# Two-layer trunk: adaptive norms, attention/SSD/pool mixer and gated feed-forward network

A Trainium2 kernel in Tile, and a series of changes to it. Each change is traced through the code, then its result is given.

The kernel runs two layers over 1024 tokens with the feature dimension on partitions; each layer has a mixer (attention, state-space scan, pooling) and a gated feed-forward part. Most weight products split both operands into a high and a low part (`wcast`, `hl`) and add three products in PSUM. The up projection of the feed-forward part handles 22 units by a seven-product block scheme: `X` collects `B11`, `T2`, `T3` and `T4` with copies taken between them, `V` collects `T1` and `B22`, and `V1` holds `B21`. Operands other than `B11` and `B21` are made step by step by the generator `others`, weights come through `wr` buffers prepared per unit, and results go to `G` and `U`, then through `finish` to `act_d` in DRAM. Dependencies between tiles order all engines, and each tag of a pool has a fixed number of buffers, given at a tile's first write.

## The kernel

This version passes the check below. Parts that the changes do not touch are left out, as marked.

~~~python
import math
from contextlib import ExitStack
import concourse.bass as bass
import concourse.tile as tile
from concourse import mybir
from concourse._compat import with_exitstack
F32 = mybir.dt.float32
F32R = mybir.dt.float32r
I32 = mybir.dt.int32
AF = mybir.ActivationFunctionType
ALU = mybir.AluOpType
PSUM = bass.MemoryType.PSUM
T = 1024
D = 1024
L = 2
EPS = 1e-6
NFF = 22
GROUPS = (4, 4, 4, 4, 2, 4)
ORDER = ("a1 A1 B0 a1 A1 C0 a3 A1 a2 A2 X0 A2 a3 A1 a1 X1 A1 a2 b1 z0 b2 s1 A1 B1 A1 b1 s1 b2 s1 A1 s1 b2 z1 "
         "s1 A1 b1 s3 b4 C1 A2 s1 A1 X3 A1 X2 A3 u0 m1 t1 A2 m1 t1 A1 t1 u1 A1 z2 p0 p1 o t1 z3 t2 x q1 t2 y "
         "q3 n1 v0 q3 n1 q1 v1")
START = "x0 x1 c0 h0 w0 S0 S1 C0 R0 R1 H0 X0 M0 c1 h1 w1 C1 H1 N1"
WP4 = 8 * 132
RING = ("ex",) * 6 + ("pm", "pt") * 2 + ("xd", "bc", "th") * 2
CUTS = ((0, 512, 1024), (0, 512, 1024), (0, 512, 768, 1024))
_COLS = [("n1g", 8), ("n2g", 8), ("adab", 48), ("cw", 32), ("cb", 8), ("sng", 4), ("psc", 2),
         ("dsk", 4), ("dtb", 8), ("alog", 8)]
_OFF = {}
_n = 0
for _k, _w in _COLS:
    _OFF[_k] = _n
    _n += _w
NPAR = _n
CH_B = (4, 8)
CH_C = (5, 9)
CH_XS = (6, 7, 10, 11)
CH_Z = (12, 13, 14, 15)
CH_U = (16, 17)
@with_exitstack
def tile_trunk(ctx, tc, xT_d, c_d, ck_d, adas_d, pos_d, par_d, pff_d, fg_d, adaw_d, win_d, wv_d, poolw_d, wout_d, up_d, down2_d, down_d,
# ... lines 41 to 45 left out
    const = ctx.enter_context(tc.tile_pool(name="const", bufs=1))
    hp = ctx.enter_context(tc.tile_pool(name="hp", bufs=16))
    iop = ctx.enter_context(tc.tile_pool(name="iop", bufs=16))
    p4p = ctx.enter_context(tc.tile_pool(name="p4p", bufs=3))
    p2p = ctx.enter_context(tc.tile_pool(name="p2p", bufs=3))
    rawp = ctx.enter_context(tc.tile_pool(name="rawp", bufs=2))
    whp = ctx.enter_context(tc.tile_pool(name="whp", bufs=4))
    wlp = ctx.enter_context(tc.tile_pool(name="wlp", bufs=4))
    smp = ctx.enter_context(tc.tile_pool(name="smp", bufs=2))
    psA = ctx.enter_context(tc.tile_pool(name="psA", bufs=2, space=PSUM))
    psB = ctx.enter_context(tc.tile_pool(name="psB", bufs=4, space=PSUM))
    drp = ctx.enter_context(tc.tile_pool(name="drp", bufs=1, space=bass.MemoryType.DRAM))
    nosync = mybir.DependencyInfo(mybir.DependencyClass.NoSync, mybir.DependencyReason.DATA)
    def after(ins, dep, info=nosync):
        if dep is not None:
            tc.add_manual_dep(ins.ins, dep.ins.name, info, reason="order of the phases")
        return ins
    def ht(name):
        return hp.tile([128, T], F32R, tag="h", name=name)
    def io(name, dt=F32):
        return iop.tile([128, T], dt, tag="io", name=name)
    def p4(name, dt=F32, n=T):
        return p4p.tile([128, WP4], dt, tag="p4", name=name)[:, 0:n]
    def p2(name, tag, bufs):
        return p2p.tile([128, 512], F32, tag=tag, name=name, bufs=bufs)
    def pa(name):
        return psA.tile([128, T], F32, tag="pa", name=name)
    def pb(name, tag):
        return psB.tile([128, 512], F32, tag=tag, name=name, bufs=2 if tag == "ps" else 1)
    def sm(name, n, tag=None, bufs=None):
        return smp.tile([128, n], F32, tag=tag or name, name=name, bufs=bufs or 1)
    HALF = (slice(0, 512), slice(512, 1024))
    PARTS = [[slice(a, b) for a, b in zip(p, p[1:])] for p in CUTS]
    ident = const.tile([128, 128], F32, name="ident")
    tri = const.tile([128, 128], F32, name="tri")
    ones = const.tile([128, 128], F32, name="ones")
    neg = const.tile([128, 512], F32, name="neg")
    crow = const.tile([128, 40], F32, name="crow")
    fg = const.tile([128, 8], F32, name="fg")
    eps = const.tile([128, 1], F32, name="eps")
    cact = const.tile([128, D], F32, name="cact")
    ccol = const.tile([128, 8], F32, name="ccol")
    par = [const.tile([128, NPAR], F32, name=f"par{l}") for l in range(L)]
    mod = [const.tile([128, 48], F32, name=f"mod{l}") for l in range(L)]
    mod2 = const.tile([128, 8], F32, name="mod2")
    acol = [const.tile([128, 16], F32, name=f"acol{l}") for l in range(L)]
    nc.gpsimd.memset(ones, 1.0)
    nc.gpsimd.memset(eps, EPS)
    nc.scalar.dma_start(ccol, ck_d)
    nc.scalar.dma_start(cact, c_d.to_broadcast([128, D]))
    nc.scalar.dma_start(par[0], par_d[0])
    nc.scalar.dma_start(ident, cmask_d[0, :, 0:128])
    def P(l, key, i=0, n=1):
        o = _OFF[key] + i
        return par[l][:, o:o + n]
    x = []
    act.activation(ccol, ccol, AF.Silu)
    act.activation(cact, cact, AF.Silu)
    def ada_col(l, j, take=None):
        for i in range(2):
            r = take("araw") if take else rawp.tile([128, 528], F32, tag="raw", name="araw")[:, 0:512]
            nc.sync.dma_start(r, adaw_d[l, j, :, HALF[i]])
            dve.scalar_tensor_tensor(r, r, 1.0, cact[:, HALF[i]], ALU.mult, ALU.mult,
                                     accum_out=mod[l][:, j:j + 1] if i == 0 else mod2[:, j % 8:j % 8 + 1])
        if j % 8 == 7:
            s = slice(j - 7, j + 1)
            dve.tensor_tensor(mod[l][:, s], mod[l][:, s], mod2, op=ALU.add)
            ada_fin(l, j // 8, 0, 8)
    def ada_fin(l, part, k, n):
        s = slice(part * 8 + k, part * 8 + k + n)
        dve.tensor_tensor(mod[l][:, s], mod[l][:, s], P(l, "adab", part * 8 + k, n), op=ALU.add)
        if part in (1, 4):
            w = (0 if part == 1 else 8) + k
            dve.scalar_tensor_tensor(acol[l][:, w:w + n], mod[l][:, s], 1.0,
                                     P(l, "n1g" if part == 1 else "n2g", k, n), ALU.add, ALU.mult)
    def wcast(raw, n):
        hi = whp.tile([128, 528], F32R, tag="wh", name="whi")
        lo = wlp.tile([128, 528], F32R, tag="wl", name="wlo")
        act.copy(hi[:, 0:n], raw)
        dve.tensor_tensor(lo[:, 0:n], raw, hi[:, 0:n].bitcast(F32), op=ALU.subtract)
        return hi, lo
    def wload(src, n):
        return [wcast(wraw(src[:, i * n:(i + 1) * n], n), n) for i in range(2)]
    def vweights(l):
        return wload(wv_d[l, 0], 528) + wload(wv_d[l, 1], 528)
    def table(dep):
        return after(nc.scalar.preload_act_table_set("natural_log_exp_and_others"), dep)
    def rstd_from(ss_ps, n, out, tmp, tab):
        after(act.activation(out, ss_ps, AF.Ln, bias=eps, scale=1.0 / n), tab)
        act.activation(out, out, AF.Exp, scale=-0.5)
        dve.scalar_tensor_tensor(tmp, out, -0.5 / n, out, ALU.mult, ALU.mult)
        dve.scalar_tensor_tensor(tmp, ss_ps, n * EPS, tmp, ALU.add, ALU.mult)
        dve.scalar_tensor_tensor(out, tmp, 1.5, out, ALU.add, ALU.mult)
    def square_add(acc, t, first, eng=dve):
        if first:
            return act.activation(acc, t, AF.Square)
        sq = p2("sq", "nh", 3)[:, 0:acc.shape[-1]]
        r = act.activation(sq, t, AF.Square)
        eng.tensor_tensor(acc, acc, sq, op=ALU.add)
        return r
    def rstd(acc, n, tab):
        w = acc.shape[-1]
        ps = pb("ssps", "pt")[:, 0:w]
        mm(ps, ones, acc, start=True, stop=True)
        rs = p2("rs", "nr", 2)[:, 0:w]
        rstd_from(ps, n, rs, acc, tab)
        return rs
    def rstd_begin(acc, n, tag, tab):
        nb = acc.shape[-1] // 128
        ps = pa("ssps")[:, 0:512] if tag == "pa" else pb("ssps", tag)
        for b in range(nb):
            mm(ps[:, b:b + 1], acc[:, b * 128:(b + 1) * 128], ones[:, 0:1], start=True, stop=True)
        r, t = sm("rcol", 4, bufs=2), sm("rtmp", 4, bufs=2)
        rstd_from(ps[:, 0:nb], n, r[:, 0:nb], t[:, 0:nb], tab)
        return ps, r, nb
    def rstd_spread(ps, r, nb):
        for b in range(nb):
            spread_last[0] = mm(ps[:, b * 128:(b + 1) * 128], r[:, b:b + 1].to_broadcast([128, 128]), ident, start=True, stop=True)
        return ps[:, 0:nb * 128]
    spread_last = [None]
    def modulate(l, which, k, hs, rs, hi, lo):
        t = p2("ht", "nh", 3)[:, 0:rs.shape[-1]]
        dve.scalar_tensor_tensor(t, x[k][:, hs], acol[l][:, which * 8 + k:which * 8 + k + 1], rs, ALU.mult, ALU.mult)
        j = (24 if which else 0) + k
        shc = mod[l][:, j:j + 1]
        act.activation(hi[k][:, hs], t, AF.Identity, bias=shc)
        dve.scalar_tensor_tensor(lo[k][:, hs], t, shc, hi[k][:, hs].bitcast(F32), ALU.add, ALU.subtract)
    def htiles(name):
        t = [(ht(f"{name}h"), ht(f"{name}l")) for _ in range(8)]
        return [a for a, _ in t], [b for _, b in t]
    def gemm(ps, w, hi, lo, s, kk):
        n = len(w)
        for i in range(n):
            (wh, wl), k = w[i], kk[i]
            mm(ps, wh, hi[k][:, s], start=i == 0, stop=False)
            mm(ps, wh, lo[k][:, s], start=False, stop=False)
            mm(ps, wl, hi[k][:, s], start=False, stop=i == n - 1)
    def cols(hi, lo, n):
        return [(hi[:, k * 128:(k + 1) * 128], lo[:, k * 128:(k + 1) * 128]) for k in range(n)]
    def chunk_w(src):
        return [w for hi, lo in wload(src, 512) for w in cols(hi, lo, 4)]
    def proj_half(w, ps, hi, lo, hf):
        gemm(ps[:, HALF[hf]], w, hi, lo, HALF[hf], range(8))
    def proj(src, hi, lo, name, begun=None):
        if begun:
            w, ps = begun
        else:
            w, ps = chunk_w(src), pa(name)
            proj_half(w, ps, hi, lo, 0)
        proj_half(w, ps, hi, lo, 1)
        return ps
    def wspare(raw, p4s):
        if p4s:
            t = p4("wkeep", F32R)
            hi, lo = t[:, 0:512], t[:, 512:1024]
        else:
            hi, lo = [p2p.tile([128, 512], F32R, tag="th", name="wkeep", bufs=2)[:] for _ in range(2)]
        act.copy(hi, raw)
        dve.tensor_tensor(lo, raw, hi.bitcast(F32), op=ALU.subtract)
        return cols(hi, lo, 4)
    def wraw(src, n):
        raw = rawp.tile([128, 528], F32, tag="raw", name="wraw")
        nc.sync.dma_start(raw[:, 0:n], src)
        return raw[:, 0:n]
# ... lines 210 to 284 left out
    posi = smp.tile([128, 64], I32, tag="dtsp", name="posi", bufs=1)
    nc.scalar.dma_start(posi, pos_d)
    trig_d = drp.tile([2, 8, 2, T], F32, name="trig_d")
    rope_d = drp.tile([128, T], F32, name="rope_d")
# ... lines 289 to 292 left out
    x_d = drp.tile([8, 128, T], F32, name="x_d")
    def rope_table(dep):
# ... lines 295 to 300 left out
        MAGIC = 1.5 * 2.0 ** 23
# ... lines 302 to 309 left out
        PI_ = 3.1415925
# ... lines 311 to 319 left out
    def mixer_start(l, hi, lo, wv):
        vs = [io(f"V{i}")[:].rearrange("p (b n) -> p b n", n=256) for i in range(2)]
        return {"l": l, "h": (hi, lo), "w": wv, "V": vs, "dt": sm("dtt", 64)}
# ... lines 323 to 344 left out
    def layer(l, hi, lo, end, st):
# ... lines 346 to 350 left out
        def qkproj(ch):
            ps = proj(win_d[l, ch], hi, lo, f"qk{ch}", st.get(ch))
            q = io(f"qk{ch}")
            act.copy(q, ps)
            qk[ch] = q
        def rope(j):
            R = p4("R")
            at = [(qk[2 * j + i][48:80], 32 * i) for i in range(2)]
            for t, p in at:
                nc.gpsimd.dma_start(R[p:p + 32], t)
                for i in range(2):
                    nc.gpsimd.dma_start(R[64 + p + i:96 + p:2], t[1 - i::2])
            dve.tensor_tensor(R, R, rt, op=ALU.mult)
            dve.tensor_tensor(R[0:64], R[0:64], R[64:128], op=ALU.add)
            for t, p in at:
                nc.gpsimd.dma_start(t, R[p:p + 32])
# ... lines 367 to 387 left out
        VX = io("VX")
        vx = VX[:].rearrange("p (r n) -> p r n", r=4)
        v_d = drp.tile([T, 256], F32, name=f"v_d{l}")
# ... lines 391 to 395 left out
        def vdiag(j):
            VY = io("VY")
            vy = VY[:].rearrange("p (i r n) -> p i r n", i=2, r=4)
            for hh in range(2):
                pr = slice(64 * hh, 64 * hh + 64)
                nc.gpsimd.memset(vy[pr, :, :, 64 - 64 * hh:128 - 64 * hh], 0.0)
                for i in range(2):
                    src = v_d[512 * i * (1 - hh):512 * i * (1 - hh) + 256].rearrange("(q r) n -> q r n", r=4)
                    c = (2 * j + hh) * 64
                    nc.scalar.dma_start(vy[pr, i, :, 64 * hh:64 * hh + 64], src[:, :, c:c + 64])
            return vy
# ... lines 407 to 436 left out
        acs_d = drp.tile([8, 2, 512], F32, name=f"acs_d{l}")
# ... lines 438 to 463 left out
        def softmax(S, spans, stats, P):
            nm = sm("nm", 4, bufs=3)
            for c, (a, b, m, mx, ls) in enumerate(spans):
                dve.tensor_tensor_reduce(P[:, a:b], S[:, a:b], neg[:, m:m + b - a], 1.0, -3e38, ALU.add, ALU.max, mx)
            nv = nm[:, 0:len(spans)]
            dve.tensor_scalar(nv if len(stats.shape) == 2 else nv.rearrange("p (t h) -> p t h", h=2), stats, -0.125, None,
                              op0=ALU.mult)
            for c, (a, b, m, mx, ls) in enumerate(spans):
                act.activation(P[:, a:b], P[:, a:b], AF.Exp, bias=nm[:, c:c + 1], scale=0.125, accum_out=ls)
        def attention(j):
            qq, kk, ql = stack(j)
            vy = vdiag(j)
            OF, OT, OL = p4("OF", n=WP4), p4("OT", n=WP4), p4("OL", n=WP4)
# ... lines 477 to 482 left out
            for r in range(4):
                S = pb("S", "ps")
                P = p2("P", "pm", 2)
# ... lines 486 to 496 left out
                PT = p2("PT", "pt", 2)
                act.copy(PT, tp)
                O = pb("O", "po")
# ... lines 500 to 507 left out
            o_d = drp.tile([T, 132], F32, name=f"o_d{l}{j}")
# ... lines 509 to 511 left out
            for i in range(8):
                k0, n = max(i - 1, 0) * 128, min(i + 1, 2) * 128
                qs = slice(i * 128, i * 128 + 128)
                S = pb("S", "ps")
                P = p2("P", "pm", 2)
# ... lines 517 to 526 left out
                PT = p2("PT", "pt", 2)
                act.copy(PT[:, 0:2 * n], tp[:, 0:2 * n])
                O = pb("O", "po")
# ... lines 530 to 538 left out
            M = sm("M", 16).rearrange("p (b h) -> p b h", h=2)
            W = sm("W", 32).rearrange("p (i b h) -> p i b h", i=2, h=2)
            Z = sm("Z", 32).rearrange("p (i b h) -> p i b h", i=2, h=2)
# ... lines 542 to 562 left out
        def convsilu(ch, cc, name):
            ps = proj(win_d[l, ch], hi, lo, name)
            acc = io(name)
            act.activation(acc, ps, AF.Identity, bias=cwh[:, 32 + cc:33 + cc], scale=cwh[:, 24 + cc:25 + cc])
            for s in (1, 2, 3):
                w = cwh[:, (3 - s) * 8 + cc:(3 - s) * 8 + cc + 1]
                dve.scalar_tensor_tensor(acc[:, s:T], ps[:, 0:T - s], w, acc[:, s:T], ALU.mult, ALU.add)
            for hf in range(2):
                th = p2("th", "th", 2)
                act.activation(th, acc[:, HALF[hf]], AF.Tanh)
                dve.scalar_tensor_tensor(acc[:, HALF[hf]], th, 1.0, acc[:, HALF[hf]], ALU.add, ALU.mult)
            return acc
        def zsilu(j):
            ps = proj(win_d[l, CH_Z[j]], hi, lo, f"z{j}")
            z = io(f"z{j}")
            for hf in range(2):
                hs = HALF[hf]
                th = p2("th", "th", 2)
                act.activation(th, ps[:, hs], AF.Tanh, scale=0.5)
                dve.scalar_tensor_tensor(z[:, hs], th, 1.0, ps[:, hs], ALU.add, ALU.mult)
            return z
        def ssd_chunk(g, c, Bt, Ct, xs, H):
# ... lines 585 to 591 left out
            cb = smp.tile([128, 256], F32, tag="cb", name="cb", bufs=2)
            dve.tensor_tensor(cb[:, 0:128], pr[:, 0:128], tri, op=ALU.mult)
            act.copy(cb[:, 128:256], pr[:, 128:256])
            xd = smp.tile([128, 2, 4, 64], F32, tag="xd", name="xd", bufs=2)
            p4h = pr[:, 256:512].rearrange("p (h e) -> p h e", h=4)
            dve.tensor_tensor(xd[:, 0], p4h, dt3[:, c, h4].unsqueeze(2).to_broadcast([128, 4, 64]), op=ALU.mult)
            bc = smp.tile([128, 512], F32, tag="bc", name="bc", bufs=2)
            nc.gpsimd.dma_start(bc, acs_d[c, g:g + 1].to_broadcast([128, 512]))
            bc4 = bc[:].rearrange("p (j h n) -> p j h n", j=2, h=2)
            E = p2("E", "nr", 2)
# ... lines 602 to 614 left out
            if c < 7:
                dve.tensor_tensor(xd[:, 1], xd[:, 0], ds3[:, c, h4].unsqueeze(2).to_broadcast([128, 4, 64]), op=ALU.mult)
                st = pb("st", "pt")
                mm(st[:, 0:256], cb[:, 128:256], xd[:, 1].rearrange("p h e -> p (h e)"), start=True, stop=True)
                Hn = smp.tile([128, 256], F32, tag="H", name=f"H{g}", bufs=2)
                if c == 0:
                    act.copy(Hn, st[:, 0:256])
                else:
# ... lines 623 to 625 left out
                    dve.tensor_tensor(Hn, Hn, st[:, 0:256], op=ALU.add)
            Yp = pb("Yp", "po")
            for h in range(4):
                p0 = 64 * (h % 2)
                mm(Yp[p0:p0 + 64, (h // 2) * 128:(h // 2) * 128 + 128], xd[:, 0, h, :],
                             Lm[:, h * 128:(h + 1) * 128], start=True, stop=True)
            if c > 0:
                for j in range(2):
                    mm(Yp[:, 256 + j * 128:384 + j * 128], H[:, j * 128:(j + 1) * 128], Ct[:, cs], start=True, stop=True)
            yo = Yp[:, 0:256]
            if c > 0:
# ... lines 637 to 643 left out
        def ssd_norm(g):
            Y = xs[2 * g:2 * g + 2]
            for j in range(2):
                dve.scalar_tensor_tensor(Y[j], Y[j], 0.5, z[g * 2 + j], ALU.mult, ALU.mult)
            for hf in range(2):
                hs = HALF[hf]
                acc = p2("acc", "nr", 2)[:]
                for j in range(2):
                    sq = square_add(acc, Y[j][:, hs], j == 0)
# ... lines 653 to 655 left out
                yield
        def split(src, h_, l_, halves=(0, 1)):
            for hf in halves:
                act.copy(h_[:, HALF[hf]], src[:, HALF[hf]])
                dve.tensor_tensor(l_[:, HALF[hf]], src[:, HALF[hf]], h_[:, HALF[hf]].bitcast(F32), op=ALU.subtract)
            return h_, l_
        def pool_in(cc):
            ps = proj(win_d[l, CH_U[cc]], hi, lo, f"u{cc}")
            u = io(f"u{cc}")
            act.copy(u, ps)
            return u
        def pool(cc, u):
# ... lines 668 to 670 left out
            def dbl(src, w, p0):
                o = p4("ps1")
                act.copy(o[p0:128, 0:w], src[p0:128, 0:w])
                dve.tensor_tensor(o[p0:128, w:T], src[p0:128, w:T], src[p0:128, 0:T - w], op=ALU.add)
                return o
            if cc == 0:
                res = [(s, 0), (dbl(s, 2, 64), 64)]
            else:
                s = dbl(s, 2, 0)
                s = dbl(s, 4, 0)
                res = [(s, 0), (dbl(s, 8, 64), 64)]
            for gi, (r, p0) in enumerate(res):
                w = (2, 4, 8, 16)[cc * 2 + gi]
                pp = slice(p0, p0 + 64)
                if gi == 0:
                    pd = p4("pd")
                dve.scalar_tensor_tensor(pd[pp], r[pp], 1.0 / w, u[pp], ALU.mult, ALU.subtract)
                e = sm("early", 16)
                dve.tensor_tensor(e[pp], r[pp, 0:16], crow[pp, 8 + cc * 16:24 + cc * 16], op=ALU.mult)
                dve.tensor_tensor(pd[pp, 0:16], e[pp], u[pp, 0:16], op=ALU.subtract)
            h_, l_ = ht("plh"), ht("pll")
            pw = p2("pw", "th", 2)[:, 0:128]
            nc.scalar.dma_start(pw, poolw_d[l, cc])
            for hf in range(2):
                pp_ = pb("plp", "pt")
                mm(pp_, pw, pd[:, HALF[hf]], start=True, stop=True)
                sc = P(l, "psc", cc)
                act.activation(h_[:, HALF[hf]], pp_, AF.Identity, scale=sc)
                dve.scalar_tensor_tensor(l_[:, HALF[hf]], pp_, sc, h_[:, HALF[hf]].bitcast(F32), ALU.mult, ALU.subtract)
            return h_, l_
        todo = [p * 8 + k for p in (2, 4, 3) for k in range(8)] if l == 0 else []
        oT = [None, None]
        Bt, Ct, xs, z, us = [None] * 2, [None] * 2, [None] * 4, [None] * 4, [None] * 2
        def ssd(g):
            H = None
            for c in range(8):
                H = ssd_chunk(g, c, Bt[g], Ct[g], xs[2 * g:2 * g + 2], H)
                yield
        def project(t):
            g, i = int(t[1]), t[0]
            if i == "B":
                Bt[g] = convsilu(CH_B[g], 4 + g, f"B{g}")
            elif i == "C":
                Ct[g] = convsilu(CH_C[g], 6 + g, f"C{g}")
            elif i == "X":
                xs[g] = convsilu(CH_XS[g], g, f"xs{g}")
            elif i == "z":
                z[g] = zsilu(g)
            else:
                us[g] = pool_in(g)
        def take(it, n):
            for _ in range(n):
                next(it, None)
        steps = {"a": attention(0), "b": attention(1), "s": ssd(0), "t": ssd(1), "m": ssd_norm(0), "n": ssd_norm(1)}
        pl, x = [], []
        for t in ORDER.split():
            if t[0] in "BCXzu":
                project(t)
            elif t[0] == "A":
                for _ in range(int(t[1:])):
                    if todo:
                        ada_col(0, todo.pop(0))
            elif t[0] in steps:
                take(steps[t[0]], int(t[1:]))
            elif t == "x":
                for k in range(8):
                    x.append(io(f"xx{l}_{k}"))
                    nc.scalar.dma_start(x[k], x_src[k])
            elif t[0] == "p":
# ... lines 740 to 743 left out
            elif t == "y":
                yh = [io("yh", F32R) for _ in range(4)]
                yl = [io("yl", F32R) for _ in range(2)] + [ht("yl") for _ in range(2)]
                for j in range(2):
                    split(xs[j], yh[j], yl[j])
# ... lines 749 to 752 left out
    def ffn(l, ys, end):
        nonlocal x
        xf_d = drp.tile([8, 128, T], F32, name=f"xf_d{l}")
        act_d = [drp.tile([128, T], F32, name=f"act_d{l}_{f}") for f in range(NFF)]
        H0, H1 = HALF
        dsh = sm("dsh", 4)
        dve.tensor_tensor(dsh, mod[l][:, 28:32], mod[l][:, 24:28], op=ALU.subtract)
        acol2 = lambda k: acol[l][:, 8 + k:9 + k]
        sh2 = lambda k: mod[l][:, 24 + k:25 + k]
        ops = {n: [None] * 4 for n in ("B11", "B21", "B22", "T1", "T2", "T3", "T4")}
        ring = [0]
        def wr(name, dt=F32):
            ring[0] += 1
            t = RING[(ring[0] - 1) % len(RING)]
            return (smp if t in ("xd", "bc") else p2p).tile([128, 512], dt, tag=t, name=name, bufs=RING.count(t))[:]
        def both(t):
            return t[:, H0], t[:, H1]
        def store(k, hs):
            nc.scalar.dma_start(xf_d[k, :, hs], x[k][:, hs])
        def first_half(k, hs, rs):
            t = x[k][:, hs]
            dve.scalar_tensor_tensor(t, t, acol2(k), rs, ALU.mult, ALU.mult)
            n = "B11" if k < 4 else "B21"
            h_, l_ = ops[n][k % 4] = both(ht(n))
            act.activation(h_, t, AF.Identity, bias=sh2(k))
            dve.scalar_tensor_tensor(l_, t, sh2(k), h_.bitcast(F32), ALU.add, ALU.subtract)
        def hl(h_, l_, raw):
            act.copy(h_, raw)
            dve.tensor_tensor(l_, raw, h_.bitcast(F32), op=ALU.subtract)
        def others(rs):
            for k in range(8):
                t = x[k][:, H1]
                dve.scalar_tensor_tensor(t, t, acol2(k), rs, ALU.mult, ALU.mult)
                if k < 4:
                    nc.gpsimd.tensor_tensor(x[k][:, H0], t, x[k][:, H0], op=ALU.subtract)
            t2 = [r[:, h] for r in (p4("T2"), p4("T2")) for h in HALF]
            for j in range(4):
                dve.scalar_tensor_tensor(t2[j], x[j + 4][:, H1], sh2(j + 4), x[j][:, H0], ALU.add, ALU.subtract)
                h24, l24 = ht("T24h"), ht("T24l")
                ops["T2"][j], ops["T4"][j] = zip(both(h24), both(l24))
                hl(*ops["T2"][j], t2[j])
            yield "T2"
            for j in range(4):
                h13, l13 = io("T13h", F32R), io("T13l", F32R)
                ops["T1"][j], ops["T3"][j] = zip(both(h13), both(l13))
                hl(*ops["T1"][j], x[j][:, H0])
            yield "T1"
            for j in range(4):
                t12 = x[j][:, H1]
                dve.scalar_tensor_tensor(t12, x[j + 4][:, H1], dsh[:, j:j + 1], t12, ALU.add, ALU.subtract)
                hl(*ops["T3"][j], t12)
            yield "T3"
            for j in range(4):
                t21 = x[j + 4][:, H0]
                dve.scalar_tensor_tensor(t21, t21, sh2(j + 4), t2[j], ALU.add, ALU.subtract)
                hl(*ops["T4"][j], t21)
            yield "T4"
            for j in range(4):
                t22 = x[j + 4][:, H1]
                h_, l_ = ops["B22"][j] = both(io("B22", F32R))
                act.activation(h_, t22, AF.Identity, bias=sh2(j + 4))
                dve.scalar_tensor_tensor(l_, t22, sh2(j + 4), h_.bitcast(F32), ALU.add, ALU.subtract)
            yield "B22"
        steps, made = [], {"B11", "B21"}
        def second_half(hs, rs):
            steps.append(others(rs))
        def product(ps, raw, name, first, dep=None, w=None):
            while name not in made:
                made.add(next(steps[0]))
            wh, wl = w or wcast(raw, 512)
            for k in range(4):
                c = slice(k * 128, k * 128 + 128)
                h_, l_ = ops[name][k]
                after(mm(ps, wh[:, c], h_, start=first and k == 0, stop=False, skip_group_check=not first), dep)
                mm(ps, wh[:, c], l_, start=False, stop=False, skip_group_check=not first)
                mm(ps, wl[:, c], h_, start=False, stop=k == 3, skip_group_check=not first)
        pas = []
        def chain(f):
            if f % 2 == 0:
                pas.append(pa("px"))
            return pas[-1][:, HALF[f % 2]]
        units = {}
        class Unit:
            pass
        def up_w(name, c, i):
            t = wr(name)
            nc.sync.dma_start(t, up_d[l, c, :, HALF[i]])
            return t
        FIRST = ((0, 0), (0, 1), (1, 0), (1, 1), (2, 0), (3, 0), (2, 1))
        def begin():
            for i, (f, second) in enumerate(FIRST):
                raw, w = wraw(up_d[l, f, :, HALF[second]], 512), None
                if i > 3:
                    w = wr("wkeep", F32R), wr("wkeep", F32R)
                    hl(*w, raw)
                if not second:
                    units.setdefault(f, Unit()).X = chain(f)
                    product(units[f].X, raw, "B11", True, spread_last[0] if i == 3 else None, w)
                else:
                    units[f].V1 = pb("pv", ("ps", "ps", "po")[f])
                    product(units[f].V1, raw, "B21", True, spread_last[0] if i == 3 else None, w)
        def prepare(f):
            u = units.setdefault(f, Unit())
            begun = any(g == f for g, _ in FIRST)
            op = nc.gpsimd.tensor_tensor
            u.A11, u.S3, u.A22 = up_w("A11", f, 0), up_w("A21", NFF + f, 0), up_w("A22", NFF + f, 1)
            u.S1 = wr("S1")
            u.S2 = u.A11 if begun else wr("S2")
            op(u.S1, u.S3, u.A22, op=ALU.add)
            op(u.S3, u.A11, u.S3, op=ALU.subtract)
            op(u.S2, u.S1, u.A11, op=ALU.subtract)
            u.A12 = up_w("A12", f, 1)
            u.S4 = u.A12 if (f, 1) in FIRST else wr("S4")
            op(u.S4, u.A12, u.S2, op=ALU.subtract)
        def evict(t, ps):
            with tc.high_priority():
                act.copy(t, ps)
            return t
        def add(t, ps, s):
            with tc.high_priority():
                dve.tensor_tensor(t, ps, s, op=ALU.add)
        def unit(f):
            if f:
                p = units[f - 1]
            if f < NFF:
                if f > 1:
                    prepare(f)
                u = units[f]
                begun = hasattr(u, "X")
                if not begun:
                    u.X = chain(f)
                    product(u.X, u.A11, "B11", True)
                s1 = evict(p2("s1", "nh", 3), u.X)
            if f:
                product(p.X, p.A22, "T4", False)
                evict(p.U[:, H0], p.X)
            if f < NFF:
                product(u.X, u.S2, "T2", False)
                u.U2 = evict(p2("U2", "nr", 2), u.X)
            last = f == NFF - 1
            if last:
                u.V1 = pb("pv", ("ps", "po")[f % 2])
                product(u.V1, u.A12, "B21", True)
            if f:
                product(p.V, p.S4, "B22", False)
                add(p.G[:, H1], p.V, p.U2)
            if f > 1:
                finish(f - 2)
            if f == NFF:
                return
            u.V = pb("pv", ("pt", "ps", "ps", "pt")[f] if f < 4 else ("ps", "pt")[f % 2])
            if f == 0:
                product(u.V, u.S1, "T1", True)
            product(u.X, u.S3, "T3", False)
            U3 = evict(p2("U3", "nh", 3), u.X)
            if not hasattr(u, "V1"):
                u.V1 = pb("pv", ("ps", "po")[f % 2])
                product(u.V1, u.A12, "B21", True)
            u.G, u.U = io("G"), io("U")
            add(u.G[:, H0], u.V1, s1)
            if f:
                product(u.V, u.S1, "T1", True)
            add(u.U[:, H1], u.V, U3)
        def conv(t, cc, name):
            acc = p4(name)
            act.activation(acc, t, AF.Identity, bias=pff[:, 132 + cc:133 + cc], scale=pff[:, 88 + cc:89 + cc])
            for s in (1, 2):
                dve.scalar_tensor_tensor(acc[:, s:T], t[:, 0:T - s], pff[:, (2 - s) * 44 + cc:(2 - s) * 44 + cc + 1],
                                         acc[:, s:T], ALU.mult, ALU.add)
            return acc
        pff = sm("pff", 176)
        nc.scalar.dma_start(pff, pff_d[l])
        prepare(0)
        prepare(1)
        accum_last(wout_d[l, 1], ys, 16, l, None, PARTS[0], first_half, begin, second_half, store)
        todo = [(0, 40 + k) for k in range(8)] + [(1, p * 8 + k) for p in (1, 0, 2, 4, 3, 5) for k in range(8)] if l == 0 else []
        def ada(n, take=None):
            for _ in range(n):
                if todo:
                    ada_col(*todo.pop(0), take)
        def acts(fs, pool):
            out = []
            for f in fs:
                h_, l_ = pool("ah"), pool("al")
                for hs in HALF:
                    raw = wr("raw")
                    nc.sync.dma_start(raw, act_d[f][:, hs])
                    act.copy(h_[:, hs], raw)
                    dve.tensor_tensor(l_[:, hs], raw, h_[:, hs].bitcast(F32), op=ALU.subtract)
                out.append((h_, l_))
            return out
        si = None
        def finish(f):
            nonlocal si
            p = units.pop(f)
            g = conv(p.G, f, "fg")
            u = conv(p.U, NFF + f, "fu")
            si = act.activation(g, g, AF.Silu)
            dve.tensor_tensor(g, g, u, op=ALU.mult)
            nc.sync.dma_start(act_d[f], g)
        for f in range(NFF + 1):
            if f == NFF:
                m0 = acts(range(GROUPS[0]), ht)
            unit(f)
            if f > 6 and f % 2:
                ada(1)
        finish(NFF - 1)
        x = []
        for k in range(8):
            x.append(io(f"xd{l}_{k}"))
            nc.scalar.dma_start(x[k], xf_d[k])
        f0 = 0
        for g, n in enumerate(GROUPS):
            fs = range(f0, f0 + n)
            f0 += n
            if g == len(GROUPS) - 1:
                accum_last(down_d[l, g - 1], acts(fs, lambda m: io(m, F32R)), 40, l, si, *end)
            else:
                m = acts(fs, ht) if g else m0
                for i, _ in enumerate(accum_group(down_d[l, g] if n == 4 else down2_d[l], m, 40, l)):
                    ada(1 + (n > 2 and i % 2), wr)
    cnt_ = [0]
    def accum(ps, n, hs, gcol, l):
        dve.scalar_tensor_tensor(x[n][:, hs], ps, mod[l][:, gcol + n:gcol + n + 1], x[n][:, hs],
                                 ALU.mult, ALU.add)
    def acc_ps():
        cnt_[0] += 1
        return pb("dn", ("ps", "ps", "po")[cnt_[0] % 3])
    def wquad(src, n, kept, m=4):
        raw = wraw(src[n], m * 128)
        return wspare(raw, n < 7) if kept and n > 3 else cols(*wcast(raw, m * 128), m)
    def accum_group(src, m, gcol, l):
        mh, ml = zip(*m)
        for n in range(8):
            w = wquad(src, n, False, len(m))
            ps = pa("dq")
            for hs in HALF:
                gemm(ps[:, hs], w, mh, ml, hs, range(len(m)))
            dve.scalar_tensor_tensor(x[n], ps, mod[l][:, gcol + n:gcol + n + 1], x[n], ALU.mult, ALU.add)
            yield
    def accum_last(src, m, gcol, l, dep, parts, then, early, rest=None, store=None):
        mh, ml = zip(*m)
        tab = table(dep)
        w, done = [], None
        for hs in parts:
            acc = p2("acc", "nr", 2)[:, 0:hs.stop - hs.start]
            for n in range(8):
                if not done:
                    w.append(wquad(src, n, True))
                elif early:
                    then(n, *done)
                ps = acc_ps()[:, 0:hs.stop - hs.start]
                gemm(ps, w[n], mh, ml, hs, range(4))
                accum(ps, n, hs, gcol, l)
                if store:
                    store(n, hs)
                square_add(acc, x[n][:, hs], n == 0, nc.gpsimd if rest and n < 7 else dve)
                if done and not early:
                    then(n, *done)
            done = hs, rstd_spread(*rstd_begin(acc, D, "pt", tab))
        if early:
            early()
        if rest:
            rest(*done)
        else:
            for n in range(8):
                then(n, *done)
    def final(k, hs, rs):
        t = x[k][:, hs]
        dve.scalar_tensor_tensor(t, t, fg[:, k:k + 1], rs, ALU.mult, ALU.mult)
        nc.sync.dma_start(out_d[k, :, hs], t)
    st = {}
    for l in range(L):
        if l + 1 < L:
            nxt, nst = [], {}
            def mod1(k, hs, rs):
                if not nxt:
                    nxt.extend(htiles("h1"))
                modulate(l + 1, 0, k, hs, rs, *nxt)
            def first_mixer():
                n = l + 1
                nst.update(mixer_start(n, *nxt, vweights(n)))
                vproj(nst, range(4), ("pa", "pa"))
                for ch in range(2):
                    w = [c for i in range(2) for c in wspare(wraw(win_d[n, ch, :, HALF[i]], 512), ch + i < 2)]
                    nst[ch] = (w, pa("qk0"))
                    proj_half(*nst[ch], *nxt, 0)
                for k in range(8):
                    nc.scalar.dma_start(x_d[k], x[k])
# ... lines 1042 to 1045 left out
_OUT = "out_dram"
# ... lines 1047 to 1071 left out
def layout(i):
    import numpy as np
    a = {k: np.asarray(v) for k, v in i.items()}
    con = np.ascontiguousarray
    o = {}
    o["xT"] = con(a["x"][0].T.reshape(8, 128, T))
    o["c"] = con(a["c"])
    o["ck"] = con(a["c"].reshape(8, 128).T)
    o["adas"] = con(a["ada_w"][0][:, 1024:2048].reshape(4, 2, 128, 2, 512).transpose(3, 0, 2, 1, 4)).reshape(8, 128, 1024)
    o["pos"] = con(np.tile(a["positions"].reshape(16, 64), (8, 1)))
    def col(v, n):
        return v.reshape(n, 128).T
    par = np.empty((L, 128, NPAR), np.float32)
    for l in range(L):
        put = lambda k, v: par[l].__setitem__((slice(None), slice(_OFF[k], _OFF[k] + v.shape[1])), v)
        put("n1g", col(a["norm1_g"][l], 8))
        put("n2g", col(a["norm2_g"][l], 8))
        put("adab", col(a["ada_b"][l], 48))
        put("cw", col(a["ssd_conv_w"][l], 32))
        put("cb", col(a["ssd_conv_b"][l], 8))
        put("sng", col(a["ssd_norm_g"][l], 4))
        put("psc", col(a["pool_scale"][l], 2))
        put("dsk", col(np.repeat(a["ssd_d"][l], 64), 4))
        put("dtb", np.broadcast_to(a["ssd_dt_bias"][l], (128, 8)))
        put("alog", np.broadcast_to(a["ssd_a_log"][l], (128, 8)))
    o["par"] = par
    o["pff"] = con(np.stack([np.concatenate([col(a["ffn_conv_w"][l], 132), col(a["ffn_conv_b"][l], 44)], 1) for l in range(L)]))
    o["fg"] = con(col(a["final_g"], 8))
    o["adaw"] = con(a["ada_w"].reshape(L, D, 48, 128).transpose(0, 2, 3, 1))
    w = a["w_in"]
    q0, k0, v0, u0 = 1800, 2056, 2312, 1544
    st = [q0, k0, q0 + 128, k0 + 128, 1024, 1280, 512, 640, 1152, 1408, 768, 896, 0, 128, 256, 384, u0, u0 + 128]
    pair = np.arange(16).reshape(2, 8).T.reshape(16)
    rot = np.concatenate([np.arange(16, 64), pair, 64 + pair, np.arange(80, 128)])
    cols = np.concatenate([s + (rot if i < 4 else np.arange(128)) for i, s in enumerate(st)])
    kn = lambda m, n: m.reshape(L, 8, 128, n, 128).transpose(0, 3, 2, 1, 4)
    o["win"] = con(kn(w[:, :, cols], 18)).reshape(L, 18, 128, 1024)
    vcol = np.concatenate([np.arange(v0, v0 + 256), np.arange(1536, 1544)])
    o["wv"] = con(w[:, :, vcol].reshape(L, 2, 4, 128, 264).transpose(0, 1, 3, 2, 4)).reshape(L, 2, 128, 1056)
    pw = np.zeros((L, 2, 128, 128), np.float32)
    for g in range(4):
        s = slice(64 * (g % 2), 64 * (g % 2) + 64)
        pw[:, g // 2, s, s] = a["pool_w"][:, g]
    o["poolw"] = pw
    four = lambda m, n: con(m.reshape(L, n, 4, 128, 8, 128).transpose(0, 1, 4, 3, 2, 5)).reshape(L, n, 8, 128, 512)
    o["wout"] = con(four(a["w_out"], 2)[:, ::-1])
    o["up"] = con(kn(a["ffn_up"], 44)).reshape(L, 44, 128, 1024)
    dn = a["ffn_down"]
    o["down2"] = con(dn[:, 2048:2304].reshape(L, 2, 128, 8, 128).transpose(0, 3, 2, 1, 4)).reshape(L, 8, 128, 256)
    o["down"] = four(con(np.concatenate([dn[:, 0:2048], dn[:, 2304:]], 1)), 5)
    o["cmask"], o["crow"] = _constants()
    return o
def kernel(**inputs):
    import concourse.bacc as _bacc
    from concourse.bass_utils import run_bass_kernel_spmd as _run
    nc = _bacc.Bacc("TRN2", target_bir_lowering=False, num_devices=1, dynamic_dma_scratch_size=4096)
    arrays, args = {}, []
    for name, v in layout(inputs).items():
        arrays[f"in_{name}"] = v
        args.append(nc.dram_tensor(f"in_{name}", v.shape, mybir.dt.from_np(v.dtype), kind="ExternalInput").ap())
    args.append(nc.dram_tensor(_OUT, (8, 128, T), F32, kind="ExternalOutput").ap())
    with tile.TileContext(nc) as tc:
        tile_trunk(tc, *args)
    r = _run(nc, [arrays], core_ids=[0])
    import numpy as np
    return np.ascontiguousarray(r.results[0][_OUT].reshape(D, T).T)[None]
~~~

## The check

Each version is built for the chip and then run in the instruction-level simulator with its race detector on. The run must end, and the outputs must be finite and agree with the reference within bounds. A version can fail by a data race (a PSUM bank conflict among them), a semaphore race, a deadlock, NaN or inf, wrong values, a read of memory that it has not written, or a refusal by the build. The simulator fills memory that was never written with NaN and refuses most reads of bytes that still belong to an earlier tile. Tile gives a tile its slot at its first write; tiles of one tag take their slots in the order in which the code first writes them, while other ready work may be reordered; a deadlock over slots is found when the kernel is built.

## Change 1, to the kernel above

~~~diff
--- before.py
+++ after.py
@@ -802,6 +802,7 @@
                 dve.scalar_tensor_tensor(t12, x[j + 4][:, H1], dsh[:, j:j + 1], t12, ALU.add, ALU.subtract)
                 hl(*ops["T3"][j], t12)
             yield "T3"
+            b22 = [io("B22", F32R) for _ in range(4)]
             for j in range(4):
                 t21 = x[j + 4][:, H0]
                 dve.scalar_tensor_tensor(t21, t21, sh2(j + 4), t2[j], ALU.add, ALU.subtract)
@@ -809,7 +810,7 @@
             yield "T4"
             for j in range(4):
                 t22 = x[j + 4][:, H1]
-                h_, l_ = ops["B22"][j] = both(io("B22", F32R))
+                h_, l_ = ops["B22"][j] = both(b22[j])
                 act.activation(h_, t22, AF.Identity, bias=sh2(j + 4))
                 dve.scalar_tensor_tensor(l_, t22, sh2(j + 4), h_.bitcast(F32), ALU.add, ALU.subtract)
             yield "B22"
@@ -871,48 +872,73 @@
         def add(t, ps, s):
             with tc.high_priority():
                 dve.tensor_tensor(t, ps, s, op=ALU.add)
-        def unit(f):
-            if f:
-                p = units[f - 1]
-            if f < NFF:
-                if f > 1:
-                    prepare(f)
-                u = units[f]
-                begun = hasattr(u, "X")
-                if not begun:
-                    u.X = chain(f)
-                    product(u.X, u.A11, "B11", True)
-                s1 = evict(p2("s1", "nh", 3), u.X)
-            if f:
-                product(p.X, p.A22, "T4", False)
-                evict(p.U[:, H0], p.X)
-            if f < NFF:
-                product(u.X, u.S2, "T2", False)
-                u.U2 = evict(p2("U2", "nr", 2), u.X)
-            last = f == NFF - 1
-            if last:
-                u.V1 = pb("pv", ("ps", "po")[f % 2])
-                product(u.V1, u.A12, "B21", True)
-            if f:
-                product(p.V, p.S4, "B22", False)
-                add(p.G[:, H1], p.V, p.U2)
-            if f > 1:
-                finish(f - 2)
-            if f == NFF:
-                return
-            u.V = pb("pv", ("pt", "ps", "ps", "pt")[f] if f < 4 else ("ps", "pt")[f % 2])
-            if f == 0:
-                product(u.V, u.S1, "T1", True)
+        def p1(f):
+            u = units[f]
+            if not hasattr(u, "X"):
+                u.X = chain(f)
+                product(u.X, u.A11, "B11", True)
+            u.s1 = evict(p2("s1", "nh", 3), u.X)
+        def p6(f):
+            u = units[f]
+            product(u.X, u.S2, "T2", False)
+            u.U2 = evict(p2("U2", "nr", 2), u.X)
+        def p7(f):
+            u = units[f]
             product(u.X, u.S3, "T3", False)
-            U3 = evict(p2("U3", "nh", 3), u.X)
+            u.U3 = evict(p2("U3", "nh", 3), u.X)
+        def p4_(f):
+            u = units[f]
+            product(u.X, u.A22, "T4", False)
+            evict(u.U[:, H0], u.X)
+        def p2_(f):
+            u = units[f]
             if not hasattr(u, "V1"):
                 u.V1 = pb("pv", ("ps", "po")[f % 2])
                 product(u.V1, u.A12, "B21", True)
+        def p5(f):
+            u = units[f]
+            u.V = pb("pv", ("pt", "ps", "ps", "pt")[f] if f < 4 else ("ps", "pt")[f % 2])
+            product(u.V, u.S1, "T1", True)
             u.G, u.U = io("G"), io("U")
-            add(u.G[:, H0], u.V1, s1)
-            if f:
-                product(u.V, u.S1, "T1", True)
-            add(u.U[:, H1], u.V, U3)
+            add(u.G[:, H0], u.V1, u.s1)
+        def p5_end(f):
+            u = units[f]
+            add(u.U[:, H1], u.V, u.U3)
+        def p3(f):
+            u = units[f]
+            product(u.V, u.S4, "B22", False)
+            add(u.G[:, H1], u.V, u.U2)
+        def unit(f):
+            if f == 0:
+                for g in (0, 1):
+                    p1(g)
+                    p6(g)
+                p5(0)
+                p7(0)
+                p5_end(0)
+                return
+            if f == 1:
+                p7(1)
+                p4_(0)
+                p5(1)
+                p5_end(1)
+                p3(0)
+                return
+            if f < NFF:
+                prepare(f)
+                p1(f)
+            p4_(f - 1)
+            if f < NFF:
+                p6(f)
+            if f == NFF - 1:
+                p2_(f)
+            p3(f - 1)
+            finish(f - 2)
+            if f < NFF:
+                p7(f)
+                p2_(f)
+                p5(f)
+                p5_end(f)
         def conv(t, cc, name):
             acc = p4(name)
             act.activation(acc, t, AF.Identity, bias=pff[:, 132 + cc:133 + cc], scale=pff[:, 88 + cc:89 + cc])
~~~

The change splits `unit` into one helper per product, runs products of units 0 and 1 interleaved at the start, and makes the four `B22` `tile()` calls ahead of the `T4` step. Two things are to be checked: whether the `io` slots suffice for the `G` and `U` of units 0 and 1 plus all `B22` tiles, and whether each `V` gets a PSUM buffer without waiting on itself.

Pool `iop` has 16 buffers. Eight `x` tiles and eight `T13h`/`T13l` tiles fill it; the `T3` step last reads `x[0]` to `x[3]`, which returns 4. A slot is given at the first write, so `b22 = [io("B22", F32R) for _ in range(4)]` reserves nothing. The first writes are `G` and `U` of unit 0, `G` in `p5(1)`, `U` in `p5_end(1)`, and only then, under `p3(0)`, the activation into `B22`. The four earlier tiles take all 4 buffers.

`B22` now needs one of 16. The `T13` tiles serve every unit. `x[4]` to `x[7]` are last read by the `B22` step itself. `G` of unit 0 leaves in `finish(0)`, after `p3(0)` has used `B22`; `U` leaves with `fu`, whose `p4` tile follows `fg`. Unit 1's pair waits for its own `p3`. 8 + 4 + 4 = 16: the circle is closed.

`V` of unit 0 takes `pt`, last read in the `T2` step. Unit 1's takes the `ps` buffer that `p5(0)` frees by adding `V1`. That place holds; the `io` slots deadlock.

Verdict: it deadlocks.

Result: the version deadlocked.

~~~text
DeadlockException: Deadlock detected!
Tile pff_13347 (needed by I-13348, InstDMACopy from kernel.py::950) is waiting for a slot of tag 'pff' (without tag= or offset=, a tile's tag is its name) of pool 'smp' (bufs=1); all of that tag's slots are held by pff_3913.
Tile B22_4627 (needed by I-4681, InstActivation from kernel.py::814) is waiting for a slot of tag 'io' of pool 'iop' (bufs=16); all of that tag's slots are held by G_4575, G_4677, T13h_4543, T13h_4547, T13h_4551, T13h_4555, T13l_4544, T13l_4548, T13l_4552, T13l_4556, U_4576, U_4678, xx0_4_3494, xx0_5_3496, xx0_6_3498, xx0_7_3500.
Tile A12_5122 (needed by I-5123, InstDMACopy from kernel.py::840) is waiting for a slot of tag 'pt' of pool 'p2p' (bufs=2); all of that tag's slots are held by A12_4833, A22_4827.
[cut]
~~~

## Change 2, to the kernel above

~~~diff
--- before.py
+++ after.py
@@ -21,7 +21,6 @@
          "q3 n1 v0 q3 n1 q1 v1")
 START = "x0 x1 c0 h0 w0 S0 S1 C0 R0 R1 H0 X0 M0 c1 h1 w1 C1 H1 N1"
 WP4 = 8 * 132
-RING = ("ex",) * 6 + ("pm", "pt") * 2 + ("xd", "bc", "th") * 2
 CUTS = ((0, 512, 1024), (0, 512, 1024), (0, 512, 768, 1024))
 _COLS = [("n1g", 8), ("n2g", 8), ("adab", 48), ("cw", 32), ("cb", 8), ("sng", 4), ("psc", 2),
          ("dsk", 4), ("dtb", 8), ("alog", 8)]
@@ -763,8 +762,8 @@
         ring = [0]
         def wr(name, dt=F32):
             ring[0] += 1
-            t = RING[(ring[0] - 1) % len(RING)]
-            return (smp if t in ("xd", "bc") else p2p).tile([128, 512], dt, tag=t, name=name, bufs=RING.count(t))[:]
+            t = ("pm", "pt", "th", "xd", "bc")[ring[0] % 5]
+            return (smp if t in ("xd", "bc") else p2p).tile([128, 512], dt, tag=t, name=name, bufs=2)[:]
         def both(t):
             return t[:, H0], t[:, H1]
         def store(k, hs):
@@ -842,7 +841,7 @@
         def begin():
             for i, (f, second) in enumerate(FIRST):
                 raw, w = wraw(up_d[l, f, :, HALF[second]], 512), None
-                if i > 3:
+                if i in (4, 5):
                     w = wr("wkeep", F32R), wr("wkeep", F32R)
                     hl(*w, raw)
                 if not second:
@@ -854,7 +853,7 @@
         def prepare(f):
             u = units.setdefault(f, Unit())
             begun = any(g == f for g, _ in FIRST)
-            op = nc.gpsimd.tensor_tensor
+            op = dve.tensor_tensor if f == 1 else nc.gpsimd.tensor_tensor
             u.A11, u.S3, u.A22 = up_w("A11", f, 0), up_w("A21", NFF + f, 0), up_w("A22", NFF + f, 1)
             u.S1 = wr("S1")
             u.S2 = u.A11 if begun else wr("S2")
@@ -875,7 +874,7 @@
             if f:
                 p = units[f - 1]
             if f < NFF:
-                if f > 1:
+                if f:
                     prepare(f)
                 u = units[f]
                 begun = hasattr(u, "X")
@@ -923,7 +922,6 @@
         pff = sm("pff", 176)
         nc.scalar.dma_start(pff, pff_d[l])
         prepare(0)
-        prepare(1)
         accum_last(wout_d[l, 1], ys, 16, l, None, PARTS[0], first_half, begin, second_half, store)
         todo = [(0, 40 + k) for k in range(8)] + [(1, p * 8 + k) for p in (1, 0, 2, 4, 3, 5) for k in range(8)] if l == 0 else []
         def ada(n, take=None):
@@ -1124,7 +1122,7 @@
 def kernel(**inputs):
     import concourse.bacc as _bacc
     from concourse.bass_utils import run_bass_kernel_spmd as _run
-    nc = _bacc.Bacc("TRN2", target_bir_lowering=False, num_devices=1, dynamic_dma_scratch_size=4096)
+    nc = _bacc.Bacc("TRN2", target_bir_lowering=False, num_devices=1)
     arrays, args = {}, []
     for name, v in layout(inputs).items():
         arrays[f"in_{name}"] = v
~~~

The change replaces `RING` by five two-buffer tags taken in turn, moves `prepare(1)` into `unit(1)` on `dve`, keeps fewer `wkeep` weights, and drops the `dynamic_dma_scratch_size` argument. Two things are to be checked: whether every `wr` tile gets a slot without waiting on a product that itself needs that tile, and whether SBUF holds the default DMA scratch once the `ex` buffers are gone.

`prepare(0)` runs before `accum_last` and calls `wr` five times: `A11` gets `pt`, `A21` `th`, `A22` `xd`, `S1` `bc`, `A12` `pm`. `u.S3` is the `A21` tile, last read by the `wcast` for `T3` in `unit(0)`. Inside `accum_last`, `wspare(raw, n < 7)` at n = 7 writes two `wkeep` tiles, tag `th`, `bufs=2`. `hi` takes the free buffer and `lo` waits for `A21`.

The `T3` `wcast` stands behind five in `begin` and those of `T2` and `T1`, with four `wh` buffers. `begin`'s are held until their products read `ops["B11"]` or `ops["B21"]`, made by `first_half` from `rs`. `rs` comes from the squares summed over n = 0 to 7, and n = 7 needs `gemm(ps, w[n], mh, ml, hs, range(4))` with `w[7]`, hence `lo`. The circle closes: deadlock.

For SBUF, six `ex` buffers of 512 × 4 bytes return 12288 bytes per partition. The Trainium skill, page "SBUF — State Buffer", gives the scratch 16 KiB, 12288 above 4096. The other tags keep two buffers, so that place holds.

Verdict: it deadlocks.

Result: the version deadlocked.

~~~text
DeadlockException: Deadlock detected!
Tile pff_13347 (needed by I-13348, InstDMACopy from kernel.py::923) is waiting for a slot of tag 'pff' (without tag= or offset=, a tile's tag is its name) of pool 'smp' (bufs=1); all of that tag's slots are held by pff_3913.
Tile A11_4706 (needed by I-4707, InstDMACopy from kernel.py::838) is waiting for a slot of tag 'pm' of pool 'p2p' (bufs=2); all of that tag's slots are held by A11_4576, A12_3925.
Tile wkeep_4096 (needed by I-4098, InstTensorTensor from kernel.py::203) is waiting for a slot of tag 'th' of pool 'p2p' (bufs=2); all of that tag's slots are held by A21_3917, wkeep_4095.
Tile dn_4180 (needed by I-4181, InstMatmult from kernel.py::179) is waiting for a slot of tag 'po' of pool 'psB' (bufs=1); all of that tag's slots are held by dn_4099.
[cut]
~~~

## Change 3, to the kernel above

~~~diff
--- before.py
+++ after.py
@@ -871,48 +871,73 @@
         def add(t, ps, s):
             with tc.high_priority():
                 dve.tensor_tensor(t, ps, s, op=ALU.add)
-        def unit(f):
-            if f:
-                p = units[f - 1]
-            if f < NFF:
-                if f > 1:
-                    prepare(f)
-                u = units[f]
-                begun = hasattr(u, "X")
-                if not begun:
-                    u.X = chain(f)
-                    product(u.X, u.A11, "B11", True)
-                s1 = evict(p2("s1", "nh", 3), u.X)
-            if f:
-                product(p.X, p.A22, "T4", False)
-                evict(p.U[:, H0], p.X)
-            if f < NFF:
-                product(u.X, u.S2, "T2", False)
-                u.U2 = evict(p2("U2", "nr", 2), u.X)
-            last = f == NFF - 1
-            if last:
-                u.V1 = pb("pv", ("ps", "po")[f % 2])
-                product(u.V1, u.A12, "B21", True)
-            if f:
-                product(p.V, p.S4, "B22", False)
-                add(p.G[:, H1], p.V, p.U2)
-            if f > 1:
-                finish(f - 2)
-            if f == NFF:
-                return
-            u.V = pb("pv", ("pt", "ps", "ps", "pt")[f] if f < 4 else ("ps", "pt")[f % 2])
-            if f == 0:
-                product(u.V, u.S1, "T1", True)
+        def p1(f):
+            u = units[f]
+            if not hasattr(u, "X"):
+                u.X = chain(f)
+                product(u.X, u.A11, "B11", True)
+            u.s1 = evict(p2("s1", "nh", 3), u.X)
+        def p6(f):
+            u = units[f]
+            product(u.X, u.S2, "T2", False)
+            u.U2 = evict(p2("U2", "nr", 2), u.X)
+        def p7(f):
+            u = units[f]
             product(u.X, u.S3, "T3", False)
-            U3 = evict(p2("U3", "nh", 3), u.X)
+            u.U3 = evict(p2("U3", "nh", 3), u.X)
+        def p4_(f):
+            u = units[f]
+            product(u.X, u.A22, "T4", False)
+            evict(u.U[:, H0], u.X)
+        def p2_(f):
+            u = units[f]
             if not hasattr(u, "V1"):
                 u.V1 = pb("pv", ("ps", "po")[f % 2])
                 product(u.V1, u.A12, "B21", True)
+        def p5(f):
+            u = units[f]
             u.G, u.U = io("G"), io("U")
-            add(u.G[:, H0], u.V1, s1)
-            if f:
-                product(u.V, u.S1, "T1", True)
-            add(u.U[:, H1], u.V, U3)
+            add(u.G[:, H0], u.V1, u.s1)
+            u.V = pb("pv", ("pt", "ps", "ps", "pt")[f] if f < 4 else ("ps", "pt")[f % 2])
+            product(u.V, u.S1, "T1", True)
+        def p5_end(f):
+            u = units[f]
+            add(u.U[:, H1], u.V, u.U3)
+        def p3(f):
+            u = units[f]
+            product(u.V, u.S4, "B22", False)
+            add(u.G[:, H1], u.V, u.U2)
+        def unit(f):
+            if f == 0:
+                for g in (0, 1):
+                    p1(g)
+                    p6(g)
+                p5(0)
+                p7(0)
+                p5_end(0)
+                return
+            if f == 1:
+                p7(1)
+                p4_(0)
+                p5(1)
+                p5_end(1)
+                p3(0)
+                return
+            if f < NFF:
+                prepare(f)
+                p1(f)
+            p4_(f - 1)
+            if f < NFF:
+                p6(f)
+            if f == NFF - 1:
+                p2_(f)
+            p3(f - 1)
+            finish(f - 2)
+            if f < NFF:
+                p7(f)
+                p2_(f)
+                p5(f)
+                p5_end(f)
         def conv(t, cc, name):
             acc = p4(name)
             act.activation(acc, t, AF.Identity, bias=pff[:, 132 + cc:133 + cc], scale=pff[:, 88 + cc:89 + cc])
~~~

The change splits `unit` into one helper per product, interleaves units 0 and 1, and has `p5` add into `G` before it computes `V`. Two things are to be checked: whether each `X` still receives `B11`, `T2`, `T3` and `T4` in order with its evictions between, and whether `B22` tiles find `io` slots after `G` and `U` of both units are first written.

`begin` starts `X` of units 0 and 1 with `B11`. For unit 0, `p1` copies it to `s1`, `p6` adds `T2` and copies, `p7` adds `T3` and copies, `p4_` adds `T4` and copies. Unit 1 does the same, with `p4_(1)` in `unit(2)`. Two units share a `pa` tile by 512-column halves; the Trainium skill, page "PSUM — Partial Sum Buffer", limits a starting matmul's clear to its own 2 KiB bank, one half. The first place holds.

`iop` has 16 buffers and 8 hold `x`. `p5(0)` first writes `G`, then the `T1` step writes eight `T13` tiles, the last in the buffer that `x[0]` leaves in `T3`. `U` of unit 0 and `G` and `U` of unit 1 take those of `x[1]` to `x[3]`. Only `p3(0)` then writes `B22`.

The 16 holders are eight `T13` tiles, used by every unit; `x[4]` to `x[7]`, last read by the `B22` step; and two `G`, two `U`. `finish(0)` releases unit 0's `G` only after `p3(0)`, and `fu`, which reads `U`, follows `fg` in tag `p4`. Unit 1's pair waits for `finish(1)`, later still. `B22` waits on itself: deadlock.

Verdict: it deadlocks.

Result: the version deadlocked.

~~~text
DeadlockException: Deadlock detected!
Tile pff_13347 (needed by I-13348, InstDMACopy from kernel.py::949) is waiting for a slot of tag 'pff' (without tag= or offset=, a tile's tag is its name) of pool 'smp' (bufs=1); all of that tag's slots are held by pff_3913.
Tile B22_4677 (needed by I-4678, InstActivation from kernel.py::813) is waiting for a slot of tag 'io' of pool 'iop' (bufs=16); all of that tag's slots are held by G_4542, G_4656, T13h_4546, T13h_4550, T13h_4554, T13h_4558, T13l_4547, T13l_4551, T13l_4555, T13l_4559, U_4543, U_4657, xx0_4_3494, xx0_5_3496, xx0_6_3498, xx0_7_3500.
Tile A12_5122 (needed by I-5123, InstDMACopy from kernel.py::839) is waiting for a slot of tag 'pt' of pool 'p2p' (bufs=2); all of that tag's slots are held by A12_4833, A22_4827.
[cut]
~~~

## Change 4, to the kernel above

~~~diff
--- before.py
+++ after.py
@@ -21,7 +21,6 @@
          "q3 n1 v0 q3 n1 q1 v1")
 START = "x0 x1 c0 h0 w0 S0 S1 C0 R0 R1 H0 X0 M0 c1 h1 w1 C1 H1 N1"
 WP4 = 8 * 132
-RING = ("ex",) * 6 + ("pm", "pt") * 2 + ("xd", "bc", "th") * 2
 CUTS = ((0, 512, 1024), (0, 512, 1024), (0, 512, 768, 1024))
 _COLS = [("n1g", 8), ("n2g", 8), ("adab", 48), ("cw", 32), ("cb", 8), ("sng", 4), ("psc", 2),
          ("dsk", 4), ("dtb", 8), ("alog", 8)]
@@ -763,8 +762,8 @@
         ring = [0]
         def wr(name, dt=F32):
             ring[0] += 1
-            t = RING[(ring[0] - 1) % len(RING)]
-            return (smp if t in ("xd", "bc") else p2p).tile([128, 512], dt, tag=t, name=name, bufs=RING.count(t))[:]
+            t = ("pm", "pt", "xd", "bc", "th")[(ring[0] - 1) // 2 % 5]
+            return (smp if t in ("xd", "bc") else p2p).tile([128, 512], dt, tag=t, name=name, bufs=2)[:]
         def both(t):
             return t[:, H0], t[:, H1]
         def store(k, hs):
@@ -842,7 +841,7 @@
         def begin():
             for i, (f, second) in enumerate(FIRST):
                 raw, w = wraw(up_d[l, f, :, HALF[second]], 512), None
-                if i > 3:
+                if i in (4, 5):
                     w = wr("wkeep", F32R), wr("wkeep", F32R)
                     hl(*w, raw)
                 if not second:
@@ -854,7 +853,7 @@
         def prepare(f):
             u = units.setdefault(f, Unit())
             begun = any(g == f for g, _ in FIRST)
-            op = nc.gpsimd.tensor_tensor
+            op = dve.tensor_tensor if f == 1 else nc.gpsimd.tensor_tensor
             u.A11, u.S3, u.A22 = up_w("A11", f, 0), up_w("A21", NFF + f, 0), up_w("A22", NFF + f, 1)
             u.S1 = wr("S1")
             u.S2 = u.A11 if begun else wr("S2")
@@ -875,7 +874,7 @@
             if f:
                 p = units[f - 1]
             if f < NFF:
-                if f > 1:
+                if f:
                     prepare(f)
                 u = units[f]
                 begun = hasattr(u, "X")
@@ -923,7 +922,6 @@
         pff = sm("pff", 176)
         nc.scalar.dma_start(pff, pff_d[l])
         prepare(0)
-        prepare(1)
         accum_last(wout_d[l, 1], ys, 16, l, None, PARTS[0], first_half, begin, second_half, store)
         todo = [(0, 40 + k) for k in range(8)] + [(1, p * 8 + k) for p in (1, 0, 2, 4, 3, 5) for k in range(8)] if l == 0 else []
         def ada(n, take=None):
@@ -1124,7 +1122,7 @@
 def kernel(**inputs):
     import concourse.bacc as _bacc
     from concourse.bass_utils import run_bass_kernel_spmd as _run
-    nc = _bacc.Bacc("TRN2", target_bir_lowering=False, num_devices=1, dynamic_dma_scratch_size=4096)
+    nc = _bacc.Bacc("TRN2", target_bir_lowering=False, num_devices=1)
     arrays, args = {}, []
     for name, v in layout(inputs).items():
         arrays[f"in_{name}"] = v
~~~

The change replaces `RING` by five two-buffer tags, each taken twice running, moves `prepare(1)` into `unit(1)` on `dve`, keeps fewer `wkeep` weights, and drops `dynamic_dma_scratch_size`. Two things are to be checked: whether the last `FIRST` entry, `(2, 1)`, gets `wcast` slots without a cycle, and whether each `wr` tile's slot is released by products not needing that tile.

`begin` calls `wcast` for entries 0, 1, 2, 3 and 6; `whp` and `wlp` have four buffers. `w[0]` to `w[3]` hold them until the second part's `gemm`, which needs nothing of `begin`. Entries 0 to 3 follow. Entry 0 reads `ops["B11"]`, made by `first_half` from the first part's `rs`, and fills `X`; it touches nothing of `(2, 1)`, and its end frees the slot for entry 6. Entry 3's added dependency, `spread_last[0]`, is a matmul of the second part. No cycle arises.

`wr` gives each tag to two successive tiles, so a tile takes a buffer from the pair ten places back. `prepare(0)` takes `pm`, `pm`, `pt`, `pt` and `xd`, so `th` is free for `wspare` at n = 7; `begin`'s last `wkeep` tile and `A11` of unit 1 take it after the second part's `gemm`. `A21` and `A22` of unit 1 follow `S2` and `S3` of unit 0, read in `unit(0)`. `S1` and `A12` follow `A22` and `S1`; `A22` is read by `T4`, the first product of `unit(1)`.

Units 2 and 3 await tiles that `begin` or the units before them have read. From unit 4, with seven tiles each, of the tiles awaited only `A22` of unit f-1 is unread when `unit(f)` begins. `T4` reads that after `B11` alone, which needs `A11`, whose buffer comes from unit f-2. Every slot returns.

Verdict: it passes the check.

Result: the version passed the check.

## Change 5, on top of change 4

~~~diff
--- before.py
+++ after.py
@@ -762,7 +762,7 @@
         ring = [0]
         def wr(name, dt=F32):
             ring[0] += 1
-            t = ("pm", "pt", "xd", "bc", "th")[(ring[0] - 1) // 2 % 5]
+            t = ("pm", "pt", "th", "xd", "bc")[ring[0] % 5]
             return (smp if t in ("xd", "bc") else p2p).tile([128, 512], dt, tag=t, name=name, bufs=2)[:]
         def both(t):
             return t[:, H0], t[:, H1]
@@ -815,10 +815,10 @@
         steps, made = [], {"B11", "B21"}
         def second_half(hs, rs):
             steps.append(others(rs))
-        def product(ps, raw, name, first, dep=None, w=None):
+        def product(ps, raw, name, first, dep=None):
             while name not in made:
                 made.add(next(steps[0]))
-            wh, wl = w or wcast(raw, 512)
+            wh, wl = wcast(raw, 512)
             for k in range(4):
                 c = slice(k * 128, k * 128 + 128)
                 h_, l_ = ops[name][k]
@@ -837,32 +837,25 @@
             t = wr(name)
             nc.sync.dma_start(t, up_d[l, c, :, HALF[i]])
             return t
-        FIRST = ((0, 0), (0, 1), (1, 0), (1, 1), (2, 0), (3, 0), (2, 1))
         def begin():
-            for i, (f, second) in enumerate(FIRST):
-                raw, w = wraw(up_d[l, f, :, HALF[second]], 512), None
-                if i in (4, 5):
-                    w = wr("wkeep", F32R), wr("wkeep", F32R)
-                    hl(*w, raw)
+            for i, (f, second) in enumerate(((0, 0), (0, 1), (1, 0), (1, 1), (2, 0), (3, 0), (2, 1))):
+                raw = wraw(up_d[l, f, :, HALF[second]], 512)
                 if not second:
-                    units.setdefault(f, Unit()).X = chain(f)
-                    product(units[f].X, raw, "B11", True, spread_last[0] if i == 3 else None, w)
+                    units[f] = Unit()
+                    units[f].X = chain(f)
+                    product(units[f].X, raw, "B11", True, spread_last[0] if i == 2 else None)
                 else:
                     units[f].V1 = pb("pv", ("ps", "ps", "po")[f])
-                    product(units[f].V1, raw, "B21", True, spread_last[0] if i == 3 else None, w)
+                    product(units[f].V1, raw, "B21", True)
+            prepare(0)
+        gt = nc.gpsimd.tensor_tensor
         def prepare(f):
             u = units.setdefault(f, Unit())
-            begun = any(g == f for g, _ in FIRST)
-            op = dve.tensor_tensor if f == 1 else nc.gpsimd.tensor_tensor
             u.A11, u.S3, u.A22 = up_w("A11", f, 0), up_w("A21", NFF + f, 0), up_w("A22", NFF + f, 1)
-            u.S1 = wr("S1")
-            u.S2 = u.A11 if begun else wr("S2")
-            op(u.S1, u.S3, u.A22, op=ALU.add)
-            op(u.S3, u.A11, u.S3, op=ALU.subtract)
-            op(u.S2, u.S1, u.A11, op=ALU.subtract)
-            u.A12 = up_w("A12", f, 1)
-            u.S4 = u.A12 if (f, 1) in FIRST else wr("S4")
-            op(u.S4, u.A12, u.S2, op=ALU.subtract)
+            u.S1, u.S2 = wr("S1"), wr("S2")
+            gt(u.S1, u.S3, u.A22, op=ALU.add)
+            gt(u.S2, u.S1, u.A11, op=ALU.subtract)
+            gt(u.S3, u.A11, u.S3, op=ALU.subtract)
         def evict(t, ps):
             with tc.high_priority():
                 act.copy(t, ps)
@@ -878,6 +871,9 @@
                     prepare(f)
                 u = units[f]
                 begun = hasattr(u, "X")
+                A12, S4 = up_w("A12", f, 1), wr("S4")
+                gt(S4, A12, u.S2, op=ALU.subtract)
+                u.S4 = S4
                 if not begun:
                     u.X = chain(f)
                     product(u.X, u.A11, "B11", True)
@@ -891,12 +887,10 @@
             last = f == NFF - 1
             if last:
                 u.V1 = pb("pv", ("ps", "po")[f % 2])
-                product(u.V1, u.A12, "B21", True)
+                product(u.V1, A12, "B21", True)
             if f:
                 product(p.V, p.S4, "B22", False)
                 add(p.G[:, H1], p.V, p.U2)
-            if f > 1:
-                finish(f - 2)
             if f == NFF:
                 return
             u.V = pb("pv", ("pt", "ps", "ps", "pt")[f] if f < 4 else ("ps", "pt")[f % 2])
@@ -906,7 +900,7 @@
             U3 = evict(p2("U3", "nh", 3), u.X)
             if not hasattr(u, "V1"):
                 u.V1 = pb("pv", ("ps", "po")[f % 2])
-                product(u.V1, u.A12, "B21", True)
+                product(u.V1, A12, "B21", True)
             u.G, u.U = io("G"), io("U")
             add(u.G[:, H0], u.V1, s1)
             if f:
@@ -921,7 +915,6 @@
             return acc
         pff = sm("pff", 176)
         nc.scalar.dma_start(pff, pff_d[l])
-        prepare(0)
         accum_last(wout_d[l, 1], ys, 16, l, None, PARTS[0], first_half, begin, second_half, store)
         todo = [(0, 40 + k) for k in range(8)] + [(1, p * 8 + k) for p in (1, 0, 2, 4, 3, 5) for k in range(8)] if l == 0 else []
         def ada(n, take=None):
~~~

The change takes `wr` tags singly in turn, drops `wkeep` from `begin`, moves `prepare(0)` into `begin`, makes `A12` and `S4` inside `unit`, and removes the `finish(f - 2)` call there. Two things are to be checked: whether `S2` of a unit gets its `wr` slot without waiting on the previous unit's `S4`, and whether every `act_d[f]` that `acts` loads has been written by `finish`.

Each unit now takes seven `wr` tiles: `A11`, `A21`, `A22`, `S1`, `S2`, `A12`, `S4`. Tags repeat every five tiles with two buffers each. `S2` of unit f is tile 7f + 5, so its tag last went to tile 7f, `S4` of unit f-1, and tile 7f - 5, the `A21` tile that holds `S3` of unit f-1. The `T3` product reads `S3` in `unit(f-1)`, so `S2` takes that buffer while `S4` stays until `B22`. The first place holds.

`acts` loads by `nc.sync.dma_start(raw, act_d[f][:, hs])`. The one writer is `nc.sync.dma_start(act_d[f], g)` in `finish`. The version it starts from calls `finish(f - 2)` for f = 2 to 22, covering 0 to 20; here only `finish(NFF - 1)` remains, covering 21. `G` and `U` of the others have no reader, so their buffers return after their last writes and nothing blocks.

At f == 22, `m0 = acts(range(GROUPS[0]), ht)` reads `act_d[0]`, which no instruction has written. The simulator's fill there is NaN.

Verdict: it produces NaN or inf.

Result: the version produced NaN or inf.

~~~text
NonfiniteError: act_d0_0_3889 has 65536 nan elements, 100%
~~~
